# A change to a kernel

A Trainium2 kernel in raw Bass. Each change is traced through the code before it is run; then its result is given, and at the end why.

## The inputs

From the reference program:

~~~python
D_MODEL = 1024
BATCH = 1
SEQ = 1024
DEPTH = 2
GRID_W = 64
CTX_LEN = 256
ROPE_BASE = 10000.0
A_HEADS = 4
A_DQK = D_MODEL // (8 * A_HEADS)
A_DV = 2 * A_DQK
A_WIDTH = A_HEADS * A_DV
A_QK = A_HEADS * 2 * A_DQK
Q_BLOCK = 128
B_HEADS = 4
B_DK = D_MODEL // (4 * B_HEADS)
B_DV = D_MODEL // (4 * B_HEADS)
B_WIDTH = B_HEADS * B_DV
B_QK = B_HEADS * B_DK
RET_CHUNK = 128
RET_LOG_GAMMA = tuple(math.log(1.0 - 2.0 ** (-5 - h)) for h in range(B_HEADS))
C_GROUPS = 4
C_WIDTH = D_MODEL // 4
C_GW = C_WIDTH // C_GROUPS
POOL_WINDOWS = (2, 4, 8, 16)
D_WIDTH = D_MODEL // 4
CONV_K = 31
MIX_WIDTH = A_WIDTH + B_WIDTH + C_WIDTH + D_WIDTH
D_FF = ((8 * D_MODEL + 3 * 256 - 1) // (3 * 256)) * 256
COL_SIZES = (A_QK, A_WIDTH, B_QK, B_WIDTH, A_QK, B_QK, B_WIDTH, B_WIDTH, C_WIDTH, 2 * D_WIDTH)
CTX_COLS = A_QK + A_WIDTH + B_QK + B_WIDTH
IN_COLS = sum(COL_SIZES)
kernel_name = 'hybrid_diffusion_parallel_groups'
_drawn_inputs = setup_inputs
def setup_inputs(seed: int = 0) -> dict:
    key = jax.random.key(seed)
    ks = jax.random.split(key, 28)
    L, D = DEPTH, D_MODEL
    def nrm(k, shape, s):
        return jax.random.normal(k, shape, jnp.float32) * s
    def gain(k, shape):
        return 1.0 + 0.1 * jax.random.normal(k, shape, jnp.float32)
    return {
        'x': nrm(ks[0], (BATCH, SEQ, D), 1.0),
        'c': nrm(ks[1], (BATCH, D), 1.0),
        'ctx': nrm(ks[2], (BATCH, CTX_LEN, D), 1.0),
        'c_ctx': nrm(ks[3], (D,), 1.0),
        'w_ada': nrm(ks[4], (L, D, 6 * D), 0.5 * D ** -0.5),
        'b_ada': nrm(ks[5], (L, 6 * D), 0.02),
        'g_pre_mix': gain(ks[6], (L, D)),
        'g_post_mix': gain(ks[7], (L, D)),
        'g_pre_ffn': gain(ks[8], (L, D)),
        'g_post_ffn': gain(ks[9], (L, D)),
        'w_in': nrm(ks[10], (L, D, IN_COLS), D ** -0.5),
        'w_out': nrm(ks[11], (L, MIX_WIDTH, D), MIX_WIDTH ** -0.5),
        'lam_q1': nrm(ks[12], (L, A_DQK), 0.1),
        'lam_k1': nrm(ks[13], (L, A_DQK), 0.1),
        'lam_q2': nrm(ks[14], (L, A_DQK), 0.1),
        'lam_k2': nrm(ks[15], (L, A_DQK), 0.1),
        'g_subln': gain(ks[16], (L, A_DV)),
        'w_pool': nrm(ks[17], (L, C_GROUPS, C_GW, C_GW), C_GW ** -0.5),
        's_pool': 0.5 + 0.1 * jax.random.normal(ks[18], (L, C_WIDTH), jnp.float32),
        'conv_w': nrm(ks[19], (L, CONV_K, 1, D_WIDTH), CONV_K ** -0.5),
        'conv_b': nrm(ks[20], (L, D_WIDTH), 0.02),
        'conv_ln_g': gain(ks[21], (L, D_WIDTH)),
        'conv_ln_b': nrm(ks[22], (L, D_WIDTH), 0.02),
        'w_conv_out': nrm(ks[23], (L, D_WIDTH, D_WIDTH), D_WIDTH ** -0.5),
        'w_ffn_gate': nrm(ks[24], (L, D, D_FF), D ** -0.5),
        'w_ffn_up': nrm(ks[25], (L, D, D_FF), D ** -0.5),
        'w_ffn_down': nrm(ks[26], (L, D_FF, D), D_FF ** -0.5),
    }
def setup_inputs(seed=0):
    import zlib
    import numpy as np
    out = dict(_drawn_inputs(seed))
    spreads = {}
    factors = {'lam_q1': 26.857,
     'lam_k1': 5.361,
     'lam_q2': 8.0,
     'lam_k2': 200.0,
     'conv_b': 8.0,
     'conv_ln_g': 2.724,
     'conv_ln_b': 35.899,
     'g_subln': 3.816,
     's_pool': 3.522}
    for name, (base, spread) in spreads.items():
        noise = np.random.default_rng([zlib.crc32(name.encode()), seed]).standard_normal(out[name].shape)
        drawn = base * np.exp(spread * noise) if base else spread * noise
        out[name] = jnp.asarray(drawn.astype(out[name].dtype))
    for name, factor in factors.items():
        out[name] = (out[name] * factor).astype(out[name].dtype)
    return out
~~~

## The kernel

This version passes the check below. Parts that the changes do not touch are left out, as marked.

~~~python
import math
from contextlib import ExitStack
import numpy as np
import concourse.bass as bass
from concourse import mybir
ALU = mybir.AluOpType
ACT = mybir.ActivationFunctionType
AX = mybir.AxisListType
F32 = mybir.dt.float32
F16 = mybir.dt.float16
P = 128
D = 1024
KD = D // P
LAYERS = 2
CTX, LAT = 256, 1024
TOK = CTX + LAT
NTILE = TOK // P
CT = CTX // P
DFF = 2816
NF = DFF // P
FPARTS = (8, 6, 8)
NIN = 22
HA, DQ, DV = 4, 32, 64
HB, DK = 4, 64
TAPS, HALF = 31, 15
PADW = HALF + CTX + HALF + LAT + HALF
SEG = ((HALF, 0, CTX), (2 * HALF + CTX, CTX, LAT))
WS, XS = 64.0, 16.0
# ... lines 29 to 35 stand in the diff
SMALLS = {"g_pre": KD * 2, "g_post": KD * 2, "conv_w": 2 * TAPS, "conv_b": 2, "ln_g": 2, "ln_b": 2,
          "s_pool": 2, "g_sub": 1}
SM_AT = {}
_at = 0
# ... lines 40 to 43 left out
def spans(t0, t1=TOK):
    return [(a, min(a + 512, t1)) for a in range(t0, t1, 512)]
def halves(l):
    return ((0, 512), (512, TOK)) if l < LAYERS - 1 else ((CTX, 768), (768, TOK))
# ... lines 48 to 50 left out
        last = l == LAYERS - 1
        for first in (1, 3):
# ... lines 53 to 57 left out
STEPS = norm_steps()
H_STEPS = [s for s in STEPS if s[0] % 2 == 0]
Y_STEPS = [s for s in STEPS if s[0] % 2]
# ... lines 61 to 63 left out
def rows_before(inst, half):
    kind = Y_STEPS if inst % 2 else H_STEPS
    return KD * ([s[0] for s in kind].index(inst) + half)
class Chain:
    def __init__(self, eng, s):
        self.eng, self.s, self.base, self.k = eng, s, 0, 0
    def link(self, ins):
        ins.then_inc(self.s, 1)
        self.k += 1
        self.eng.wait_ge(self.s, self.base + self.k)
# ... lines 74 to 79 left out
def build(nc, a, out):
    with ExitStack() as ctx:
        def sb(name, shape, dt=F32):
            return ctx.enter_context(nc.sbuf_tensor(name, shape, dt))
        def sem(name):
            return ctx.enter_context(nc.semaphore(name))
        R = sb("R", [P, 32, TOK])
        X = sb("X", [P, 4 * PADW])
        stage = sb("stage", [P, 2, KD, P])
        whi = sb("whi", [P, 2, KD, P], F16)
        wlo = sb("wlo", [P, 2, KD, P], F16)
# ... lines 91 to 93 left out
        SW = sb("SW", [P, 768])
        T = sb("T", [P, 1024])
# ... lines 96 to 111 left out
        PS = ctx.enter_context(nc.psum_tensor("PS", [P, 8, 512], F32))
        R16 = R[:, :, :].rearrange("p r t -> p (r t)").bitcast(F16).rearrange("p (r t) -> p r t", r=32)
        PSF = PS[:, :, :].rearrange("p b t -> p (b t)")
        def hl(row, part, c0, c1):
            return R16[:, row, part * TOK + c0:part * TOK + c1]
        def hlr(row, n, part, c0, w):
            return R16[:, row:row + n, bass.ds(part * TOK + c0, w)]
        def slot(s, t0=0, t1=TOK):
# ... lines 120 to 125 left out
        def half_row(row, part, c0, c1, l):
            a0, a1 = next(h for h in halves(l) if h[0] <= c0 < h[1])
            at = 2 * a0 + part * (a1 - a0) - a0
            return R16[:, row, at + c0:at + c1]
# ... lines 130 to 161 left out
        ada_rows = SW[:, 512:640]
        pv_head, o_cols = PS[:, 7, 0:P], PS[:, 7, 256:512]
        headT = SW[:, 0:512].rearrange("p (h c) -> p h c", h=HA)
# ... lines 165 to 170 stand in the diff
            b_tab=32, gate_tanh=4, roped_ps=12, roped=12, d_tab=16,
            states_zero=1, tr_ps=NTILE, v_tok=NTILE, k_tok=NTILE, vw=NTILE, kv_ps=NTILE, state=NTILE - 1, kv_fwd=NTILE - 1,
            state_fwd=NTILE - 1,
# ... lines 174 to 185 stand in the diff
        ring_landed = [sem(f"ring_landed{j}") for j in range(3)]
        S |= {n: sem(n) for n in "scores nbias maxed exps w wt_ps wt pv pv_out".split()}
        X16 = X[:, :].bitcast(F16)
# ... lines 189 to 200 left out
        def stacks(l):
            return [(m, i, j, c0, c1) for m, (i, c0, c1) in enumerate(rotary(l)) for j in range(4)]
        def at(name, l):
            return PER_LAYER[name] * l
# ... lines 205 to 211 stand in the diff
            at = l * LAYER_UNITS
            for name, q, h, n, _ in stages():
                if (name, q, h) == (stage, part, half):
                    return at
                at += n
        def gemm_list():
            out_ = []
            for l in range(LAYERS):
                for _, _, _, n, K in stages():
                    out_ += [K] * n
            return out_
        UK = gemm_list()
# ... lines 224 to 229 stand in the diff
            return sum(t < NTILE - 1 for t in B_ORDER[:i + 1])
        def first_tok(l):
            return CTX if l == LAYERS - 1 else 0
        def segs(l):
            return SEG[1:] if first_tok(l) else SEG
        def ffn_passes(l):
            out_, done = [], 0
# ... lines 237 to 260 left out
        def heads_before(l, run, name):
            total = 0
            for x in range(l + 1):
                for kind, _, nt, nk in attend_runs(x):
                    if (x, kind) == (l, run):
                        return total
                    per = {"scores": 2, "exps": 2, "wt_ps": len(key_groups(nk)), "wt": len(key_groups(nk)),
# ... lines 268 to 281 left out
        ADA_FFN = 3 * KD
# ... lines 283 to 288 left out
        ADA_F0 = ada0(1) - ADA_FFN
# ... lines 290 to 294 left out
        def pairs(eng, n, body, start=0):
            for i in range(2 * start):
                body(i, i, 0)
            if n > 2 * start + 2:
                with eng.Fori(start, n // 2 - 1) as r:
                    for j in range(2):
                        body(2 * r + j, j, r)
            for j in range(2):
                body(n - 2 + j, j, n // 2 - 1)
        @block.sync
        def _(sp):
# ... lines 306 to 310 left out
            for name, dst in (("ident", ident), ("rtab", rtab)):
                sp.dma_start(dst[:, :], a[name]).then_inc(S["consts"], 16)
# ... lines 313 to 316 left out
                             ).then_inc(ada_landed[i % KD], 16)
            def modulation(i, j):
                sp.wait_ge(S["ada_used"], i + (ADA_F0 - 1))
# ... lines 320 to 325 stand in the diff
                    for j in range(2):
                        sp.dma_start(stage[:, j, 0:K, :], src[j]).then_inc(w_landed[j], 16)
                    start = 1
                if start == n // 2:
                    return
                with sp.Fori(start, n // 2) as r:
                    for j in range(2):
                        sp.wait_ge(S["w_lo"], 2 * r + (u0 + j - 1))
                        sp.dma_start(stage[:, j, 0:K, :], src[bass.ds(2 * r + j, 1)].rearrange("a p k m -> p (a k) m")
                                     ).then_inc(w_landed[j], 16)
                        if then:
                            then(r, j)
            for l in range(LAYERS):
# ... lines 339 to 372 left out
                                     ).then_inc(ring_landed[j], 16)
                stream(unit0(l, "out") + 2, KD - 2, KD, a["w_out"][l][2:KD])
                stream(unit0(l, "out", 0, 1), KD, KD, a["w_out"][l])
# ... lines 376 to 383 stand in the diff
                            sp.wait_ge(S["vec_ready"], 2)
                            sp.dma_start(bada[:, 0:ADA_FFN], a["b_ada"][:, ADA_F0:ADA_F0 + ADA_FFN]).then_inc(S["b_ada"], 16)
                            for j in range(2):
                                modulation(j, j)
                            stream(unit0(l, "gu", q, 1) + 2, 2 * nf - 2, KD, gu[2:2 * nf], lambda r, j: modulation(2 * r + (2 + j), j))
                            stream(unit0(l, "down", q), KD, nf, down, lambda r, j: modulation(2 * r + (2 * nf + j), j))
                        else:
# ... lines 391 to 398 stand in the diff
                for d in range(KD):
                    sp.wait_ge(S["h_rows"], rows_before(4 * LAYERS - 1, h) + d + 1)
                    sp.dma_start(out[d][:, a0 - CTX:a1 - CTX], R[:, H + d, a0:a1]).then_inc(S["out_done"], 16)
            sp.wait_ge(S["out_done"], 2 * 16 * KD)
# ... lines 403 to 409 stand in the diff
                def products(k, c0, c1):
                    for q, (w, part) in enumerate(((whi, 0), (whi, 1), (wlo, 0))):
                        row = hl(row0 + k, part, c0, c1) if half_of is None else half_row(row0 + k, part, c0, c1, half_of)
                        last = mm(slot(j, t0, t1)[:, c0 - t0:c1 - t0], w[:, j, k, :], row,
                                  start=(k == 0 and q == 0), stop=(k == K - 1 and q == 2))
                    return last
                if rows_from is None:
                    for c0, c1 in spans(t0, t1):
                        for k in range(K):
# ... lines 419 to 434 stand in the diff
                    pe.wait_ge(S["y_sq_used"], (KD - 1) * (Y_STEPS.index(STEPS[k]) + 1))
                else:
                    pe.wait_ge(S["h_sq_used"], (KD - 1) * (H_STEPS.index(STEPS[k]) + 1))
                for x in range((a1 - a0) // P):
                    last = mm(PS[:, 7, x:x + 1], xrow(0)[:, a0 + x * P:a0 + (x + 1) * P], ones[:, 0:1], start=True, stop=True)
                last.then_inc(S["sumsq"], 1)
            def spread(k):
                inst, a0, a1 = STEPS[k]
                pe.wait_ge(S["diag"], k + 1)
# ... lines 444 to 462 left out
            def ada_final(unit, dst):
                pe.wait_ge(S["ada_rows"], unit + (evacuated(0) + 1))
                mm(dst, ada_rows, pick, start=True, stop=True).then_inc(S["ada_done"], 1)
            def ffn_modulation(i, j, turn):
                if not (isinstance(i, int) and i == 0):
# ... lines 468 to 473 stand in the diff
                NG, keys, done = len(groups), nk * P, tiles_before(l, run)
                def scores(r, h, c, shape=None):
                    n = 4 * r + h
                    if not (isinstance(r, int) and n == 0):
                        pe.wait_ge(s("exps"), 2 * n + (c - 1) + before("exps"))
                    if shape is not None:
                        modulation_end(*shape)
                    if c and NG == 3 and not (isinstance(r, int) and n < 2):
                        pe.wait_ge(s("wt"), NG * n - NG + before("wt"))
# ... lines 483 to 487 left out
                def turn(r, h, p):
                    n = 4 * r + h
                    k0, m = groups[p]
# ... lines 491 to 501 left out
                def values(r, h, p):
                    n = 4 * r + h
                    k0, m = groups[p]
# ... lines 505 to 515 left out
                def modulation(r, h):
                    for i in ada_step(l, run, h):
                        j = i % ADA_SLOTS[l]
                        pe.wait_ge(ring_landed[j], 16 * (l + 1) * r + (LAT // P * 16 * l + 16 * (i // ADA_SLOTS[l] + 1)))
                        ada_part(PS[:, 7, P:2 * P], ring[j])
# ... lines 521 to 594 left out
            for l in range(LAYERS):
# ... lines 596 to 762 left out
                for q, nf, h, a0, a1, done in ffn_passes(l):
                    n = 2 * nf
                    if q == 0 and h == 0:
                        for i in range(n):
                            gemm_unit(unit0(l, "gu") + i, i % 2, KD, U, x0, rows_before(4 * l + 2, 0) if i == 0 else None, x1, l)
# ... lines 768 to 784 stand in the diff
                        norm_hook(i, OUT_SLOTS[0] if l < LAYERS - 1 else LAST_SLOTS, step_of(4 * l + 3, 0))
                pe.wait_ge(S["slot_free"], unit0(l + 1, "in"))
                k = step_of(4 * l + 3, 1)
# ... lines 788 to 793 left out
        def _(act):
            A = nc.scalar.activation
            own = Chain(act, S["act_own"])
            def hi_part(v, j, K):
                act.wait_ge(w_landed[j], 8 * v + (16 - 8 * j))
# ... lines 799 to 808 stand in the diff
                        hi_part(nxt, 1 - j, UK[u0 + 1])
                    act.wait_ge(S["units"], nxt)
                    evac(i, j, r)
                pairs(act, n, body)
            def ada_out(unit, src):
                act.wait_ge(S["ada_used"], unit + 1)
                A(ada_rows, src, ACT.Copy).then_inc(S["ada_rows"], 1)
# ... lines 816 to 829 left out
            def modulated(k, d):
# ... lines 831 to 833 left out
                row = wrow(d)
# ... lines 835 to 851 left out
            def attend(l, run, t_first, nt, nk):
                s, before = (lambda n: S[n]), (lambda n: heads_before(l, run, n))
                groups = key_groups(nk)
                NG, keys, done = len(groups), nk * P, tiles_before(l, run)
# ... lines 856 to 942 left out
            for l in range(LAYERS):
# ... lines 944 to 1063 left out
                for q, nf, h, a0, a1, done in ffn_passes(l):
                    def ffn_evac(i, j, r):
# ... lines 1066 to 1080 left out
                    def down_evac(i, j, r):
                        if q == 0:
                            A(R[:, bass.ds(Y + i, 1), t0:], slot(j, t0), ACT.Copy, scale=UNS).then_inc(S["slot_free"], 1)
                    def with_rows(evac, first):
                        if l or q:
                            return evac
                        def f(i, j, r):
# ... lines 1088 to 1096 stand in the diff
                            u = unit0(l, "down", q, half) + i
                            if u + 1 < len(UK):
                                hi_part(u + 1, 1 - i % 2, UK[u + 1])
                            if half:
                                norm_slot(i, OUT_SLOTS[0] if l < LAYERS - 1 else LAST_SLOTS, k3)
                            act.wait_ge(S["slot_free"], u + 1)
# ... lines 1103 to 1112 left out
        def _(dve):
            TS, TT, STT = nc.vector.tensor_scalar, nc.vector.tensor_tensor, nc.vector.scalar_tensor_tensor
            RED = nc.vector.tensor_reduce
            own = Chain(dve, S["dve_own"])
            def lo_part(v, j, K):
# ... lines 1118 to 1127 stand in the diff
                        lo_part(nxt, 1 - j, UK[u0 + 1])
                    evac(i, j, r)
                pairs(dve, n, body)
            def inverse_root(k):
                inst, a0, a1 = STEPS[k]
                n = (a1 - a0) // P
                dve.wait_ge(S["sumsq"], k + 1)
                TS(per_tok[:, 0, 0:n], PS[:, 7, 0:n], 1.0 / D, 1e-6, ALU.mult, ALU.add).then_inc(S["mean_sq"], 1)
                dve.wait_ge(S["root"], k + 1)
# ... lines 1137 to 1165 left out
            def add_rows(k, row0, rows):
                inst, a0, a1 = STEPS[k]
                l, norm = inst // 4, inst % 4 // 2
                def scale(d):
# ... lines 1170 to 1310 left out
            for l in range(LAYERS):
# ... lines 1312 to 1342 left out
                    def f(i, j, r):
                        for x in range(taps):
                            tap(1, taps * i + (first_tap + x))
# ... lines 1346 to 1460 left out
                def gated(n):
                    tok = slice((n + tq) * P, (n + tq + 1) * P)
                    dve.wait_ge(S["yt_ps"], at("yt_ps", l) + n + 1)
                    gates = R[:, G + 6:G + 10, tok]
                    own.link(TT(gates, PS[:, 3, :].rearrange("p (j t) -> p j t", j=4), gates, ALU.mult))
                    TT(gates[:, 0:2, :], gates[:, 0:2, :], gates[:, 2:4, :], ALU.add).then_inc(S["yb_sum"], 1)
# ... lines 1467 to 1492 left out
                for v in range(A_UNITS):
                    lo_part(u0 + 16 + v + 1, (v + 1) % 2, KD)
                    for m, (i, c0, c1) in enumerate(rotary(l)):
                        if i != v - 1:
                            continue
                        w, row = c1 - c0, arow(i)
# ... lines 1499 to 1525 left out
                for q, nf, h, a0, a1, done in ffn_passes(l):
                    def ffn_evac(i, j, r):
# ... lines 1528 to 1543 left out
                        continue
                    def down_evac(i, j, r):
                        if q:
                            dve.wait_ge(S["units"], i + (unit0(l, "down", q) + 1))
# ... lines 1548 to 1560 stand in the diff
                            if u + 1 < len(UK):
                                lo_part(u + 1, 1 - i % 2, UK[u + 1])
                            if half:
                                norm_slot(i, OUT_SLOTS[0] if l < LAYERS - 1 else LAST_SLOTS, k3, Y)
                            dve.wait_ge(S["units"], u + 1)
                            row = R[:, Y + i, b0:b1]
                            STT(row, slot(i % 2, b0, b1), UNS, row, ALU.mult, ALU.add).then_inc(S["slot_free"], 1)
                k = step_of(4 * l + 3, 1)
                inverse_root(k)
                add_rows(k, Y, range(KD))
# ... lines 1571 to 1574 left out
        def _(pool):
            TT = nc.gpsimd.tensor_tensor
            own = Chain(pool, S["pool_own"])
            def add_square(k, d):
                inst, a0, a1 = STEPS[k]
                ready, used, n = ("y_sq_ready", "y_sq_used", Y_STEPS.index(STEPS[k])) if inst % 2 else \
# ... lines 1581 to 1587 left out
            def root(k):
# ... lines 1589 to 1607 left out
            for l in range(LAYERS):
                t0 = first_tok(l)
                u0 = unit0(l, "in")
# ... lines 1611 to 1621 left out
                for j in range(2):
                    pool.wait_ge(S["slot_free"], u0 + 3 + j)
                    src = Gpad[:, 2 + j, :]
# ... lines 1625 to 1645 left out
                for run, t_first, nt, nk in attend_runs(l):
                    done = tiles_before(l, run)
                    with pool.Fori(0, nt) as r:
                        pool.wait_ge(S["o_var"], r + (done + 1))
# ... lines 1650 to 1653 left out
                    add_square(k1, d)
                for i in range(KD):
                    norm_slot(i, OUT_SLOTS[l], k1)
# ... lines 1657 to 1662 stand in the diff
                for i in range(KD):
                    norm_slot(i, OUT_SLOTS[0] if l < LAYERS - 1 else LAST_SLOTS, k3)
                    add_square(k, i)
# ... lines 1666 to 1670 left out
def _tables():
    f = np.float32
    tok = np.arange(LAT)
    row, col = (tok // 64).astype(f), (tok % 64).astype(f)
    def rope(d):
        nf = d // 4
        inv = (f(10000.0) ** (-np.arange(nf, dtype=f) / f(nf))).astype(f)
# ... lines 1678 to 1725 left out
    tokens = np.concatenate([i["ctx"][0], i["x"][0]])
# ... lines 1727 to 1736 left out
    for q, nf in enumerate(FPARTS):
# ... lines 1738 to 1764 left out
~~~

## The check

Each version is built for the chip and then run in the instruction-level simulator with its race detector on. The run must end, and the outputs must be finite and agree with the reference within bounds. A version can fail by a data race, a semaphore race, a deadlock, NaN or inf, wrong values, a read of memory that it has not written, or a refusal by the build. The simulator fills memory that was never written with NaN and refuses most reads of bytes that still belong to an earlier tile.

## Change 1, to the kernel above

~~~diff
--- before.py
+++ after.py
@@ -29,7 +29,7 @@
 UNS = 1.0 / (WS * XS)
 H, U, G, Y = 0, 8, 16, 24
 CD_UNITS, B_UNITS, A_UNITS = 6, 10, 6
-LAYER_UNITS = NIN + 2 * KD + 2 * (NF + FPARTS[0]) + KD * (len(FPARTS) + 1)
+LAYER_UNITS = NIN + 2 * KD + 4 * FPARTS[0] + KD * (len(FPARTS) + 1)
 LAM_INIT = [0.8 - 0.6 * math.exp(-0.3 * l) for l in range(LAYERS)]
 LOG_GAMMA = [math.log(1.0 - 2.0 ** (-5 - h)) for h in range(HB)]
 SCORE = DQ ** -0.5 / (XS * XS)
@@ -165,6 +165,7 @@
         cross = rtab[:, 0:8]
         wend = rtab[:, 8:16]
         g128 = rtab[:, 16:18]
+        PAIRS = KD // 2
         PER_LAYER = dict(
             cd_tab=64, pads_zero=1, glu=2, conv=TAPS * 4, pooled=2, pool_ps=6, pool_hi=6, pool_done=6,
             mean_ps=1, centered=2, cd_sq=2, var_ps=1, ln_root=1, zed=2, zed_tanh=2, silu=2, pw_ps=6, pw_hi=6, pw_done=6,
@@ -174,12 +175,17 @@
             sc_ps=NTILE, masked=NTILE, y_ps=NTILE, y_mid=NTILE, y_sq=NTILE, y_var=NTILE, y_pow=NTILE, y_norm=NTILE,
             yt_ps=NTILE, yb_sum=NTILE, yb_hi=NTILE, yb_done=NTILE,
             a_tab=64, perm_ps=12, rot=12, rot_hi=12, rot_lo=12, stk_ps=48, stk_act=24, stk_dve=24,
-            vt_ps=NTILE, vt_done=NTILE, g_tanh=NF + FPARTS[0], ffn_hi=NF + FPARTS[0], ffn_lo=NF + FPARTS[0])
+            vt_ps=NTILE, vt_done=NTILE, g_tanh=2 * FPARTS[0], ffn_hi=2 * FPARTS[0], ffn_lo=2 * FPARTS[0],
+            t_sum=4 * PAIRS, t_hi=4 * PAIRS, t_lo=4 * PAIRS,
+            s_sum=4 * (NF - FPARTS[0]), s_hi=7 * (NF - FPARTS[0]), s_lo=7 * (NF - FPARTS[0]), s_done=7 * (NF - FPARTS[0]),
+            s_first=NF - FPARTS[0], s_read=7 * (NF - FPARTS[0]), s_tanh=2 * (NF - FPARTS[0]),
+            s_prod=3 * (NF - FPARTS[0]), s_half=2 * (NF - FPARTS[0]), s_low=2 * (NF - FPARTS[0]))
         S = {n: sem(n) for n in
              ("consts smalls b_ada csil c_tanh lam_dots lam_exp ada_used ada_rows ada_done pick vec_ready small_const w_hi w_lo units "
-              "slot_free act_own dve_own pool_own h_in out_done y_sq_ready y_sq_used h_sq_ready h_sq_used sumsq mean_sq root diag spread inv u_scaled u_hi u_done h_rows "
+              "slot_free act_own dve_own pool_own h_in out_done y_sq_ready y_sq_used h_sq_ready h_sq_used sumsq mean_sq root diag spread inv u_scaled u_hi u_done h_rows h_saved h_back "
               "o_ps o_sum o_var o_pow o_norm ot_ps ot_hi ot_done").split()}
         S |= {n: sem(n) for n in PER_LAYER}
+        gu_landed = [sem(f"gu_landed{j}") for j in range(2)]
         ada_landed = [sem(f"ada_landed{i}") for i in range(KD)]
         w_landed = [sem(f"w_landed{j}") for j in range(2)]
         ffn_ring_landed = [sem(f"ffn_ring_landed{j}") for j in range(2)]
@@ -205,7 +211,7 @@
         def stages():
             out_ = [("in", 0, 0, NIN, KD), ("out", 0, 0, KD, KD), ("out", 0, 1, KD, KD)]
             for q, nf in enumerate(FPARTS):
-                out_ += [("gu", q, h, 2 * nf, KD) for h in ((0, 1) if q == 0 else (0,))]
+                out_ += [("gu", q, h, 2 * nf, KD) for h in ((0, 1) if q == 0 else ())]
                 out_ += [("down", q, h, KD, nf) for h in ((0, 1) if q == len(FPARTS) - 1 else (0,))]
             return out_
         def unit0(l, stage, part=0, half=0):
@@ -224,6 +230,49 @@
         assert len(UK) == LAYERS * LAYER_UNITS
         def row_lat(l, after_mix=True):
             return CTX if l == LAYERS - 1 else 0
+        h_save = nc.dram_tensor("h_save", (KD, P, TOK), F32, kind="Internal").ap()
+        R_H16 = R16[:, H:H + KD, :].rearrange("p r t -> p (r t)")
+        R_Y = R[:, Y:Y + KD, :].rearrange("p r t -> p (r t)")
+        def half_tok(l):
+            return (TOK - first_tok(l)) // 2
+        def pieces(l):
+            if first_tok(l):
+                return [(0, 512, (halves(l)[0][0], halves(l)[1][0]))]
+            return [(0, 256, (0, 256)), (256, 384, (512, 896))]
+        def piece_in(l, n):
+            return [(o, w, cols[n]) for o, w, cols in pieces(l)]
+        def t_item(l, i, part):
+            w = half_tok(l)
+            return R_H16[:, bass.ds(2 * w * i + w * part, w)]
+        def t_row(l, i):
+            return R_Y[:, bass.ds(half_tok(l) * i, half_tok(l))]
+        PRODUCTS = (0, "t2", "t3", "t1", "t4", 2, 3)
+        READ = (None, 1, 2, 4, 5, 6, 7)
+        S_SUMS = X[:, 3200:3200 + 2048].rearrange("p (s k m) -> p s k m", s=4, k=PAIRS)
+        S_OF = {1: 1, 2: 2, 3: 0, 6: 3}
+        S_RAW = {0: (0, 0), 4: (1, PAIRS), 5: (0, PAIRS)}
+        def s_temp(l, n):
+            return (X[:, 640 * n:640 * n + 640], T[:, 0:640], SW[:, 0:640])[max(n - 3, 0)][:, 0:half_tok(l)]
+        def s_slot(nf, t):
+            return t % 4 if t < 2 or nf % 4 == 0 else (t + 2) % 4
+        def s_bank(nf, t, o, w):
+            at = 1024 * s_slot(nf, t) + (512 if o else 0)
+            return PSF[:, at:at + w]
+        def s_place(nf, t):
+            x = s_slot(nf, t)
+            return x // 2, PAIRS * (x % 2)
+        def s_base(l, q, per):
+            return per * (l * (NF - FPARTS[0]) + sum(FPARTS[1:q]))
+        def s_ahead(nf, t):
+            n = 7 * nf
+            if nf % 4 == 0:
+                first, then = ((2, 3), ()) if t == 0 else ((t + 3,), ())
+            else:
+                first, then = {0: ((), (2,)), 1: ((), (3, 4))}.get(t, ((t + 3,), ()))
+            return [x for x in first if x < n], [x for x in then if x < n]
+        def s_free(nf, t):
+            before = [x for x in range(t) if s_slot(nf, x) == s_slot(nf, t)]
+            return before[-1] if before else None
         block = ctx.enter_context(nc.Block())
         B_ORDER = [1, 0] + list(range(NTILE - 1, CT - 1, -1))
         def fwd_products(i):
@@ -320,6 +369,9 @@
                 sp.dma_start(ffn_ring[j].rearrange("p (k m) -> p k m", k=KD),
                              a["w_ada"][bass.ds(i + ADA_F0, 1)].rearrange("a p k m -> p (a k) m")
                              ).then_inc(ffn_ring_landed[j], 16)
+            def stream_one(u, K, src):
+                sp.wait_ge(S["w_lo"], u - 1)
+                sp.dma_start(stage[:, u % 2, 0:K, :], src).then_inc(w_landed[u % 2], 16)
             def stream(u0, n, K, src, then=None):
                 start = 0
                 if u0 == 0:
@@ -376,8 +428,12 @@
                 f0 = 0
                 for q, nf in enumerate(FPARTS):
                     gu, down = a["w_gu"][l][2 * f0:2 * (f0 + nf)], a[f"w_down{q}"][l]
-                    stream(unit0(l, "gu", q), 2 * nf, KD, gu)
                     if q == 0:
+                        stream(unit0(l, "gu", q), 10, KD, gu[0:10])
+                        sp.wait_ge(S["h_rows"], rows_before(4 * l + 1, 1) + KD)
+                        for d in range(KD):
+                            sp.dma_start(h_save[d], R[:, H + d, :]).then_inc(S["h_saved"], 16)
+                        stream(unit0(l, "gu", q) + 10, 2 * nf - 10, KD, gu[10:2 * nf])
                         stream(unit0(l, "gu", q, 1), 2, KD, gu[0:2])
                         if l == 0:
                             sp.wait_ge(S["u_done"], rows_before(4, 0))
@@ -391,8 +447,27 @@
                             stream(unit0(l, "gu", q, 1) + 2, 2 * nf - 2, KD, gu[2:2 * nf])
                             stream(unit0(l, "down", q), KD, nf, down)
                     else:
-                        stream(unit0(l, "down", q), KD, nf, down)
-                        if q == len(FPARTS) - 1:
+                        u = unit0(l, "down", q)
+                        for p in range(nf):
+                            for j in range(2):
+                                if p == 0:
+                                    sp.wait_ge(S["w_lo"], u - 1 + j)
+                                else:
+                                    sp.wait_ge(S["s_lo"], s_base(l, q, 7) + 7 * p - 1)
+                                    sp.wait_ge(S["s_sum"], s_base(l, q, 4) + 4 * p)
+                                sp.dma_start(stage[:, j, :, :], gu[2 * p + j]).then_inc(gu_landed[j], 16)
+                        sp.wait_ge(S["s_lo"], s_base(l, q, 7) + 7 * nf - 1)
+                        sp.wait_ge(S["s_sum"], s_base(l, q, 4) + 4 * nf)
+                        if q < len(FPARTS) - 1:
+                            stream(u, KD, nf, down)
+                        else:
+                            stream(u, 2, nf, down[0:2])
+                            sp.wait_ge(S["s_done"], s_base(l, q, 7) + 7 * nf)
+                            sp.wait_ge(S["h_saved"], 16 * KD * (l + 1))
+                            for d in range(2, KD):
+                                stream_one(u + d, nf, down[d])
+                                for x in ((0, 1), (2,), (3,), (4,), (5,), (6, 7))[d - 2]:
+                                    sp.dma_start(R[:, H + x, :], h_save[x]).then_inc(S["h_back"], 16)
                             stream(unit0(l, "down", q, 1), KD, nf, down)
                     f0 += nf
             for h, (a0, a1) in enumerate(halves(LAYERS - 1)):
@@ -403,7 +478,7 @@
         @block.tensor
         def _(pe):
             mm = nc.tensor.matmul
-            def gemm_unit(u, j, K, row0, t0, rows_from=None, t1=TOK, half_of=None):
+            def gemm_unit(u, j, K, row0, t0, rows_from=None, t1=TOK, half_of=None, ready=("u_done", 1)):
                 pe.wait_ge(S["w_lo"], u + 1)
                 if not (isinstance(u, int) and u < 2):
                     pe.wait_ge(S["slot_free"], u - 1)
@@ -419,16 +494,19 @@
                             last = products(k, c0, c1)
                 else:
                     for k in range(K):
-                        pe.wait_ge(S["u_done"], rows_from + k + 1)
+                        pe.wait_ge(S[ready[0]], rows_from + ready[1] * (k + 1))
                         for c0, c1 in spans(t0, t1):
                             last = products(k, c0, c1)
                 last.then_inc(S["units"], 1)
-            def gemm(u0, n, K, row0, t0, then=lambda i, j, r: None, rows_from=None, t1=TOK, half_of=None):
+            def gemm(u0, n, K, row0, t0, then=lambda i, j, r: None, rows_from=None, t1=TOK, half_of=None, first_unit=None):
                 def body(i, j, r):
                     first = isinstance(i, int) and i == 0
+                    if first and first_unit is not None:
+                        first_unit()
+                        return
                     gemm_unit(i + u0, j, K, row0, t0, rows_from if first else None, t1, half_of)
                     then(i, j, r)
-                pairs(pe, n, body, start=int(u0 == 0 or rows_from is not None))
+                pairs(pe, n, body, start=int(u0 == 0 or rows_from is not None or first_unit is not None))
             def per_token(k):
                 inst, a0, a1 = STEPS[k]
                 if inst % 2:
@@ -468,6 +546,39 @@
                     ada_final(i + (ADA_F0 - 1), PSF[:, bass.ds(2 * i + (7 * 512 - 2), 2)])
                 pe.wait_ge(ffn_ring_landed[j], 16 * turn + 16)
                 ada_part(PS[:, 6, 0:P], ffn_ring[j])
+            def strassen(l, q, nf):
+                u = unit0(l, "down", q)
+                done, read = s_base(l, q, 7), s_base(l, q, 7)
+                pe.wait_ge(S["t_lo"], at("t_lo", l + 1))
+                for t in range(7 * nf):
+                    p, b = divmod(t, 7)
+                    tokens = PRODUCTS[b]
+                    pe.wait_ge(S["s_lo"], done + t + 1)
+                    prev = s_free(nf, t)
+                    if prev is None:
+                        pe.wait_ge(S["slot_free"], u - 1 if t == 0 else u)
+                        if s_slot(nf, t) == 3 and l == 0 and q == 1:
+                            pe.wait_ge(S["vec_ready"], 3)
+                    elif prev % 7 == 0:
+                        pe.wait_ge(S["s_first"], s_base(l, q, 1) + prev // 7 + 1)
+                    else:
+                        pe.wait_ge(S["s_read"], read + 7 * (prev // 7) + READ[prev % 7])
+                    j, k0 = s_place(nf, t)
+                    for k in range(PAIRS):
+                        for x, (w, part) in enumerate(((whi, 0), (whi, 1), (wlo, 0))):
+                            for o, n, cols in pieces(l):
+                                if isinstance(tokens, str):
+                                    row = t_item(l, 4 * k + int(tokens[1]) - 1, part)[:, o:o + n]
+                                else:
+                                    c = cols[tokens % 2]
+                                    row = half_row(U + k + (PAIRS if tokens >= 2 else 0), part, c, c + n, l)
+                                last = mm(s_bank(nf, t, o, n), w[:, j, k0 + k, :], row,
+                                          start=(k == 0 and x == 0), stop=(k == PAIRS - 1 and x == 2))
+                    last.then_inc(S["s_done"], 1)
+            def down_first(l, q, nf, t0, t1):
+                pe.wait_ge(S["s_read"], s_base(l, q, 7) + 7 * (nf - 1) + READ[4])
+                gemm_unit(unit0(l, "down", q), 0, nf, G, t0, s_base(l, q, 2), t1, ready=("s_low", 2))
+                pe.wait_ge(S["s_read"], s_base(l, q, 7) + 7 * nf)
             def attend(l, run, t_first, nt, nk):
                 s, before = (lambda n: S[n]), (lambda n: heads_before(l, run, n))
                 groups = key_groups(nk)
@@ -768,17 +879,22 @@
                             norm_hook(i, GATE_SLOTS, step_of(4 * l + 1, 1))
                         continue
                     with_ada = l == 0 and q == 0
-                    gemm(unit0(l, "gu", q, h), n, KD, U, a0,
-                         *([ffn_modulation] if with_ada else []), t1=a1, half_of=l,
-                         **({} if q else {"rows_from": rows_before(4 * l + 2, 1)}))
-                    pe.wait_ge(S["ffn_lo"], at("ffn_lo", l) + done + nf)
+                    if q:
+                        strassen(l, q, nf)
+                    else:
+                        gemm(unit0(l, "gu", q, h), n, KD, U, a0,
+                             *([ffn_modulation] if with_ada else []), t1=a1, half_of=l,
+                             rows_from=rows_before(4 * l + 2, 1))
+                        pe.wait_ge(S["ffn_lo"], at("ffn_lo", l) + 2 * nf)
                     if q < last_q:
                         gemm(unit0(l, "down", q), KD, nf, G, t0,
-                             *([lambda i, j, r: ffn_modulation(i + 2 * nf, j, r + nf)] if with_ada else []))
+                             *([lambda i, j, r: ffn_modulation(i + 2 * nf, j, r + nf)] if with_ada else []),
+                             first_unit=(lambda: down_first(l, q, nf, t0, TOK)) if q else None)
                         if with_ada:
                             ada_final(ada0(1) - 1, PSF[:, 7 * 512 + 2 * ADA_FFN - 2:7 * 512 + 2 * ADA_FFN])
                         continue
-                    for i in range(KD):
+                    down_first(l, q, nf, x0, x1)
+                    for i in range(1, KD):
                         gemm_unit(unit0(l, "down", q) + i, i % 2, nf, G, x0, None, x1)
                     for i in range(KD):
                         gemm_unit(unit0(l, "down", q, 1) + i, i % 2, nf, G, y0, None, y1)
@@ -799,10 +915,66 @@
                 if not (isinstance(v, int) and v < 2):
                     act.wait_ge(S["units"], v - 1)
                 A(whi[:, j, 0:K, :], stage[:, j, 0:K, :], ACT.Copy, scale=WS).then_inc(S["w_hi"], 1)
-            def units(u0, n, evac):
+            def block_hi(l, q, nf, t):
+                p, b = divmod(t, 7)
+                prev = s_free(nf, t)
+                if prev is not None:
+                    act.wait_ge(S["s_done"], s_base(l, q, 7) + prev + 1)
+                else:
+                    act.wait_ge(S["units"], unit0(l, "down", q) - (1 if t < 2 else 0))
+                j, k0 = s_place(nf, t)
+                if b in S_OF:
+                    act.wait_ge(S["s_sum"], s_base(l, q, 4) + 4 * p + S_OF[b] + 1)
+                    w = S_SUMS[:, S_OF[b], :, :]
+                else:
+                    x, k = S_RAW[b]
+                    act.wait_ge(gu_landed[x], 16 * (s_base(l, q, 1) + p + 1))
+                    w = stage[:, x, k:k + PAIRS, :]
+                A(whi[:, j, k0:k0 + PAIRS, :], w, ACT.Copy, scale=-WS if b == 4 else WS).then_inc(S["s_hi"], 1)
+            def strassen(l, q, nf):
+                done, read, prod, low = s_base(l, q, 7), s_base(l, q, 7), s_base(l, q, 3), s_base(l, q, 2)
+                def gate_tanh(p, n):
+                    act.wait_ge(S["s_read"], read + 7 * p + 6 + n)
+                    if p:
+                        act.wait_ge(S["s_low"], low + 2 * p - 1 + n)
+                    A(s_temp(l, 4 + n), s_temp(l, n), ACT.Tanh, scale=UNS * 0.5).then_inc(S["s_tanh"], 1)
+                def half_hi(p, n):
+                    act.wait_ge(S["s_prod"], prod + 3 * p + 2 + n)
+                    for o, w, c in piece_in(l, n):
+                        last = A(hl(G + p, 0, c, c + w), s_temp(l, 4 + n)[:, o:o + w], ACT.Copy)
+                    last.then_inc(S["s_half"], 1)
+                for t in range(7 * nf):
+                    p, b = divmod(t, 7)
+                    first, then = s_ahead(nf, t)
+                    for x in first:
+                        block_hi(l, q, nf, x)
+                    if t == 7 * nf - 1:
+                        act.wait_ge(S["s_done"], done + 7 * nf - 2)
+                        u = unit0(l, "down", q)
+                        hi_part(u, 0, UK[u])
+                    if b == 0:
+                        if p:
+                            gate_tanh(p - 1, 1)
+                            half_hi(p - 1, 0)
+                        act.wait_ge(S["s_done"], done + t + 1)
+                        for o, w, _ in pieces(l):
+                            last = A(s_temp(l, 0)[:, o:o + w], s_bank(nf, t, o, w), ACT.Copy)
+                        last.then_inc(S["s_first"], 1)
+                    if b == 1 and p:
+                        half_hi(p - 1, 1)
+                    if b == 6:
+                        gate_tanh(p, 0)
+                    for x in then:
+                        block_hi(l, q, nf, x)
+                gate_tanh(nf - 1, 1)
+                half_hi(nf - 1, 0)
+                half_hi(nf - 1, 1)
+            def units(u0, n, evac, after=None):
                 def body(i, j, r):
                     nxt = u0 + i + 1
-                    if isinstance(i, int):
+                    if isinstance(i, int) and i == n - 1 and after is not None:
+                        after()
+                    elif isinstance(i, int):
                         if nxt < len(UK):
                             hi_part(nxt, 1 - j, UK[nxt])
                     else:
@@ -1088,9 +1260,22 @@
                             evac(i, j, r)
                             ada_out(i + (ADA_F0 + first), PS[:, 6, 0:P])
                         return f
-                    units(unit0(l, "gu", q, h), 2 * nf, with_rows(ffn_evac, 0))
+                    def with_sums(evac):
+                        def f(i, j, r):
+                            evac(i, j, r)
+                            act.wait_ge(S["t_sum"], i + (at("t_sum", l) + 1))
+                            A(t_item(l, i, 0), t_row(l, i), ACT.Copy).then_inc(S["t_hi"], 1)
+                        return f
+                    def first_blocks():
+                        for t in range(2):
+                            block_hi(l, q + 1, FPARTS[q + 1], t)
+                    if q:
+                        strassen(l, q, nf)
+                    else:
+                        act.wait_ge(S["h_saved"], 16 * KD * (l + 1))
+                        units(unit0(l, "gu", q, h), 2 * nf, with_rows(with_sums(ffn_evac), 0))
                     if q < last_q:
-                        units(unit0(l, "down", q), KD, with_rows(down_evac, 2 * nf))
+                        units(unit0(l, "down", q), KD, with_rows(down_evac, 2 * nf), first_blocks)
                         continue
                     for half, (b0, b1) in enumerate(halves(l)):
                         for i in range(KD):
@@ -1118,10 +1303,83 @@
                 dve.wait_ge(S["w_hi"], v + 1)
                 STT(wlo[:, j, 0:K, :], stage[:, j, 0:K, :], WS, whi[:, j, 0:K, :],
                     ALU.mult, ALU.subtract).then_inc(S["w_lo"], 1)
-            def units(u0, n, evac, wait=True):
+            def block_lo(l, q, nf, t):
+                b = t % 7
+                dve.wait_ge(S["s_hi"], s_base(l, q, 7) + t + 1)
+                j, k0 = s_place(nf, t)
+                if b in S_OF:
+                    w = S_SUMS[:, S_OF[b], :, :]
+                else:
+                    x, k = S_RAW[b]
+                    w = stage[:, x, k:k + PAIRS, :]
+                STT(wlo[:, j, k0:k0 + PAIRS, :], w, -WS if b == 4 else WS, whi[:, j, k0:k0 + PAIRS, :],
+                    ALU.mult, ALU.subtract).then_inc(S["s_lo"], 1)
+            def strassen(l, q, nf):
+                done, read, prod, low = s_base(l, q, 7), s_base(l, q, 7), s_base(l, q, 3), s_base(l, q, 2)
+                def gather(t, dst, src, after):
+                    p, b = divmod(t, 7)
+                    dve.wait_ge(S["s_done"], done + t + 1)
+                    if after:
+                        dve.wait_ge(S["s_read"], read + 7 * p + after)
+                    else:
+                        dve.wait_ge(S["s_first"], s_base(l, q, 1) + p + 1)
+                    for o, w, _ in pieces(l):
+                        last = TT(s_temp(l, dst)[:, o:o + w], s_temp(l, src)[:, o:o + w], s_bank(nf, t, o, w), ALU.add)
+                    last.then_inc(S["s_read"], 1)
+                def gated(p, n):
+                    dve.wait_ge(S["s_tanh"], low + 2 * p + 1 + n)
+                    last = STT(s_temp(l, 4 + n), s_temp(l, 4 + n), 1.0, s_temp(l, n), ALU.add, ALU.mult)
+                    if n == 0:
+                        last.then_inc(S["s_prod"], 1)
+                        dve.wait_ge(S["s_prod"], prod + 3 * p + 1)
+                    else:
+                        own.link(last)
+                    dve.wait_ge(S["s_read"], read + 7 * p + (4, 5)[n == 0])
+                    STT(s_temp(l, 4 + n), s_temp(l, 4 + n), 2.0 ** -17, s_temp(l, (2, 3)[n]), ALU.mult, ALU.mult
+                        ).then_inc(S["s_prod"], 1)
+                def half_lo(p, n):
+                    dve.wait_ge(S["s_half"], low + 2 * p + 1 + n)
+                    for o, w, c in piece_in(l, n):
+                        last = TT(hl(G + p, 1, c, c + w), s_temp(l, 4 + n)[:, o:o + w], hl(G + p, 0, c, c + w), ALU.subtract)
+                    last.then_inc(S["s_low"], 1)
+                for t in range(7 * nf):
+                    p, b = divmod(t, 7)
+                    first, then = s_ahead(nf, t)
+                    for x in first:
+                        block_lo(l, q, nf, x)
+                    if t == 7 * nf - 1:
+                        u = unit0(l, "down", q)
+                        lo_part(u, 0, UK[u])
+                    if b == 0 and p:
+                        half_lo(p - 1, 0)
+                        gated(p - 1, 1)
+                    if b == 1:
+                        gather(t, 1, 0, 0)
+                        if p:
+                            half_lo(p - 1, 1)
+                    if b == 2:
+                        gather(t, 2, 1, 1)
+                    if b == 3:
+                        gather(t, 3, 2, 2)
+                        gather(t, 1, 1, 1)
+                    if b == 4:
+                        gather(t, 2, 2, 3)
+                    if b == 5:
+                        gather(t, 0, 0, 0)
+                    if b == 6:
+                        gated(p, 0)
+                        gather(t, 1, 1, 4)
+                    for x in then:
+                        block_lo(l, q, nf, x)
+                half_lo(nf - 1, 0)
+                gated(nf - 1, 1)
+                half_lo(nf - 1, 1)
+            def units(u0, n, evac, after=None):
                 def body(i, j, r):
                     nxt = u0 + i + 1
-                    if isinstance(i, int):
+                    if isinstance(i, int) and i == n - 1 and after is not None:
+                        after()
+                    elif isinstance(i, int):
                         if nxt < len(UK):
                             lo_part(nxt, 1 - j, UK[nxt])
                     else:
@@ -1548,13 +1806,27 @@
                             row = R[:, bass.ds(Y + i, 1), t0:]
                             STT(row, slot(j, t0).rearrange("p (a t) -> p a t", a=1), UNS, row,
                                 ALU.mult, ALU.add).then_inc(S["slot_free"], 1)
-                    units(unit0(l, "gu", q, h), 2 * nf, ffn_evac)
+                    def with_sums(evac):
+                        def f(i, j, r):
+                            evac(i, j, r)
+                            dve.wait_ge(S["t_hi"], i + (at("t_hi", l) + 1))
+                            TT(t_item(l, i, 1), t_row(l, i), t_item(l, i, 0), ALU.subtract).then_inc(S["t_lo"], 1)
+                        return f
+                    def first_blocks():
+                        for t in range(2):
+                            block_lo(l, q + 1, FPARTS[q + 1], t)
+                    if q:
+                        strassen(l, q, nf)
+                    else:
+                        units(unit0(l, "gu", q, h), 2 * nf, with_sums(ffn_evac))
                     if q < last_q:
-                        units(unit0(l, "down", q), KD, down_evac)
+                        units(unit0(l, "down", q), KD, down_evac, first_blocks)
+                        if l == 0 and q == 0:
+                            modulation(2, ADA_F0, ADA_FFN, 7 * 512)
                         continue
                     if l == 0:
-                        modulation(2, ADA_F0, ADA_FFN, 7 * 512)
                         dve.wait_ge(S["vec_ready"], 3)
+                    dve.wait_ge(S["h_back"], 16 * KD * (l + 1))
                     for half, (b0, b1) in enumerate(halves(l)):
                         for i in range(KD):
                             u = unit0(l, "down", q, half) + i
@@ -1657,6 +1929,45 @@
                     add_square(step_of(4 * l + 1, 1), i)
                 for i in range(2 * FPARTS[0]):
                     norm_slot(i, GATE_SLOTS, step_of(4 * l + 1, 1))
+                pool.wait_ge(S["u_done"], rows_before(4 * l + 2, 1) + KD)
+                for k in range(PAIRS):
+                    for m in range(4):
+                        dst = t_row(l, 4 * k + m)
+                        for o, w, (c1, c2) in pieces(l):
+                            row = lambda r, part, c: half_row(U + k + (PAIRS if r else 0), part, c, c + w, l)
+                            d = dst[:, o:o + w]
+                            if m == 0:
+                                own.link(TT(d, row(0, 0, c2), row(0, 0, c1), ALU.subtract))
+                                own.link(TT(d, d, row(0, 1, c2), ALU.add))
+                                last = TT(d, d, row(0, 1, c1), ALU.subtract)
+                            elif m == 1:
+                                own.link(TT(d, row(1, 0, c2), t_row(l, 4 * k)[:, o:o + w], ALU.subtract))
+                                last = TT(d, d, row(1, 1, c2), ALU.add)
+                            elif m == 2:
+                                own.link(TT(d, row(1, 0, c2), row(0, 0, c2), ALU.subtract))
+                                own.link(TT(d, d, row(1, 1, c2), ALU.add))
+                                last = TT(d, d, row(0, 1, c2), ALU.subtract)
+                            else:
+                                own.link(TT(d, t_row(l, 4 * k + 1)[:, o:o + w], row(1, 0, c1), ALU.subtract))
+                                last = TT(d, d, row(1, 1, c1), ALU.subtract)
+                        last.then_inc(S["t_sum"], 1)
+                        if m < 2:
+                            pool.wait_ge(S["t_sum"], at("t_sum", l) + 4 * k + m + 1)
+                for q in range(1, len(FPARTS)):
+                    nf, sums = FPARTS[q], s_base(l, q, 4)
+                    for p in range(nf):
+                        a11, a12, a21, a22 = (stage[:, j, k:k + PAIRS, :] for j in range(2) for k in (0, PAIRS))
+                        s1, s2, s3, s4 = (S_SUMS[:, x, :, :] for x in range(4))
+                        for j in range(2):
+                            pool.wait_ge(gu_landed[j], 16 * (s_base(l, q, 1) + p + 1))
+                        TT(s1, a21, a22, ALU.add).then_inc(S["s_sum"], 1)
+                        pool.wait_ge(S["s_sum"], sums + 4 * p + 1)
+                        TT(s2, s1, a11, ALU.subtract).then_inc(S["s_sum"], 1)
+                        TT(s3, a11, a21, ALU.subtract).then_inc(S["s_sum"], 1)
+                        pool.wait_ge(S["s_sum"], sums + 4 * p + 2)
+                        if p:
+                            pool.wait_ge(S["s_lo"], s_base(l, q, 7) + 7 * p)
+                        TT(s4, a12, s2, ALU.subtract).then_inc(S["s_sum"], 1)
                 for d in range(KD):
                     add_square(k3, d)
                 k = step_of(4 * l + 3, 1)
~~~

### Trace

1. Hunks in order.
- `LAYER_UNITS` becomes 22+16+32+32 = 102.
- `PER_LAYER` gains the `t_*` and `s_*` counts; `h_saved`, `h_back` and `gu_landed` are new semaphores.
- `stages()` drops the gate/up units for q≥1.
- Helpers: `h_save` in DRAM, `t_item` over the H rows, `t_row` over the Y rows, `S_SUMS` and `s_temp` in X, T and SW, and `s_slot`/`s_bank`/`s_place`.
- SP: `stream_one`; the save of H at q=0; block loads on `gu_landed`; the restore of H among the last part's down loads.
- PE: `ready`, `first_unit`, `strassen`, `down_first`.
- ACT: `block_hi`, `strassen`, `after` in `units`, `with_sums`, a wait on `h_saved`.
- DVE: the counterparts, plus a wait on `h_back`; `modulation(2, ...)` moves to q=0.
- Pool: sums of tokens into Y, sums of weights into `S_SUMS`.

2. Is the algebra right? Weights: a11 and a12 are the two K halves of gate, a21 and a22 those of up. The Pool forms s1=a21+a22, s2=s1-a11, s3=a11-a21, s4=a12-s2. Tokens: t1=B12-B11, t2=B22-t1, t3=B22-B12, t4=t2-B21, each with its fp16 low parts added. Products b0..b6 are a11·B11, s2·t2, s3·t3, s1·t1, -a22·t4, a12·B21, s4·B22. Temps: temp1=b0+b1, temp2=temp1+b2, temp3=temp2+b3, temp1+=b3, temp2+=b4, temp0+=b5, temp1+=b6. That gives gate in temps 0 and 1 and up in temps 2 and 3, which is Winograd's form. `gated` pairs 0 with 2 and 1 with 3. The values agree.

3. Do the regions fit? X holds 4·1325 = 5300 columns. Temps 0..3 end at 2560 and `S_SUMS` ends at 5248. `t_item` needs 16·2·640 = 20480 fp16, exactly eight H rows of 2560. `t_row` needs 16·640 = 10240, exactly eight Y rows. `s_bank` puts 256 and 384 columns (layer 0) or 512 (layer 1) into banks of 512. All fit.

4. Slot reuse in `strassen` for nf=6. t=0,1 take slots 0,1, then t=2→0, 3→1, 4→2, 5→3, 6→0. PE before t=2 waits on `s_first` (prev=0), and before t=6 on `s_read` ≥ base+2 (prev=2). ACT's `block_hi(2)` follows its own copy of t=0 and waits `s_done` ≥ base+1. t=40 and 41 lie in slots 2 and 3, both with j=1, so `hi_part(u, 0, ...)` after `s_done` ≥ 7nf-2 overwrites no weights still in use. For nf=8, t=54 and 55 are again slots 2 and 3. Per p, `s_read` rises by 1+1+2+1+1+1 = 7, matching READ.

5. Temps between trips. ACT rewrites temp0 at b0 of p after `half_hi(p-1, 0)`, which waits `s_prod` ≥ 3(p-1)+2, a later DVE event than the read of temp0. `gate_tanh(p, n)` waits `s_low` ≥ low+2p-1+n, so temps 4 and 5 are free. DVE rewrites temp1 at b1 after the linked op in `gated(p-1, 1)`. These close.

6. Stage buffers. SP's load p waits `s_lo` ≥ 7p-1 and `s_sum` ≥ 4p. Block 6 is the only one outstanding and it reads `S_SUMS[3]`, not `stage`; the Pool guards that row with `s_lo` ≥ 7p before s4. This closes.

7. Saving H. SP streams ten units, then waits for `h_rows`. Whether the norm rows finish before unit 10 is needed depends on `GATE_SLOTS`, which is left out, so nothing is concluded. The overwriting of H by `t_item` waits for `h_saved` on ACT, and DVE writes after `t_hi`.

8. Restoring H at q=2, the last part. Let u = `unit0(l, "down", 2)`. SP runs:
- `stream(u, 2, nf, down[0:2])`: unit u waits `w_lo` ≥ u-1, unit u+1 waits `w_lo` ≥ u.
- the waits on `s_done` and `h_saved`.
- d=2: `stream_one(u + 2, ...)` waits `w_lo` ≥ u+1, then restores rows 0 and 1, so `h_back` rises by 32.
- d=3: `stream_one(u + 3, ...)` does `sp.wait_ge(S["w_lo"], u - 1)` with its own u, that is `w_lo` ≥ u+2; only after this is row 2 restored.

9. Who raises `w_lo` to u+1 and u+2? `lo_part(v)` increments once per unit, and `gemm_unit` waits `u + 1` for unit u. In DVE's `strassen`, at t=7nf-1, `lo_part(u, 0, UK[u])` gives u+1. So d=2 passes. The value u+2 needs `lo_part(u+1)`. Does DVE issue it inside `strassen`? After that call come only `gated`, `gather` and `half_lo`, with no further `lo_part`. The next is in the last loop, at half=0, i=0: `lo_part(u + 1, 1 - i % 2, UK[u + 1])`.

10. What stands ahead of that loop on DVE? Printed without a gap: `if l == 0: dve.wait_ge(S["vec_ready"], 3)`, then `dve.wait_ge(S["h_back"], 16 * KD * (l + 1))`, then `for half, ...`. For l=0 the threshold is 128. SP has issued two restores, so `h_back` can be at most 32. SP waits at d=3 for `w_lo` ≥ u+2; DVE waits for `h_back` ≥ 128 before producing it. Could another source help? `h_back` is incremented only in SP's d loop. `w_lo` is raised only by DVE, and every unit before u is already counted in the u+1. The SP queue cannot reach later restores past its blocked wait. The cycle is closed on every schedule.

11. Is the off-by-one in the threshold real? The body of `stream` waits `w_lo` ≥ 2r+u0+j-1 for unit u0+2r+j, the same formula as `stream_one`. Unit u+3 reuses stage slot 1 of unit u+1, so it truly needs `lo_part(u+1)`.

12. ACT and PE at that moment: ACT can run `hi_part(u+1)`, as unit u+1 was loaded, then waits for `slot_free` ≥ u+1. PE completes unit u and waits for `w_lo` ≥ u+2. Neither releases DVE.

13. Remaining places. For layer 0, `modulation(2, ...)` now follows the q=0 down evacuations, and PE waits `vec_ready` ≥ 3 before first writing slot 3 (banks 6 and 7) at q=1, so the modulation columns in bank 7 are read first. Pool operands are all in SBUF: `stage`, X, Y and U. `down_first` waits `s_read` for block 4 of the last p before writing slot 0, and `s_low` per row. No earlier fault shows in the printed lines.

14. Weighing. The wait cycle between SP and DVE in the last feed-forward part of layer 0 is certain. A fault in hidden lines (`GATE_SLOTS`, the use of X in `ffn_evac`) is only possible. The forecast is a hang: SP on `w_lo` ≥ u+2, DVE on `h_back` ≥ 128.

Verdict before the run: it deadlocks (chance of passing: 3 in 100).

### Result

The version deadlocked.

~~~text
DeadlockException: Deadlock detected!
simulate(): machine quiescent with 7 timeline(s) still parked — deadlock:
  Core 0: SP waits for DVE, DVE waits for SP.
  The program has branches, so an instruction said to be still to come may never run.
  Core 0: SP is stuck at I-577 (DMACopy, kernel.py:374): w_lo (Sem114) is 87 and must be >= 88. DVE I-22712 (TensorScalarPtr, kernel.py:1304) would add 1, but comes 1 instruction after I-22711, where DVE is stuck; 96 more instructions would add to it.
  Core 0: DVE is stuck at I-22711 (EventSemaphore, just before kernel.py:1304): h_back (Sem137) is 32 and must be >= 128. SP I-578 (DMACopy, kernel.py:470) would add 16, but comes 1 instruction after I-577, where SP is stuck; 13 more instructions would add to it.
  Core 0: PL is stuck at I-25616 (TensorTensor, kernel.py:1859): y_sq_ready (Sem122) is 16 and must be >= 18. ACT I-18077 (Activation, kernel.py:1226) would add 1, but ACT is stuck at it; 47 more instructions would add to it.
  Core 0: ACT is stuck at I-18077 (Activation, kernel.py:1226): slot_free (Sem116) is 86 and must be >= 87. DVE I-22714 (TensorScalarPtr, kernel.py:1839) would add 1, but comes 2 instructions after I-22711, where DVE is stuck; 97 more instructions would add to it.
  Core 0: PE is stuck at I-9455 (EventSemaphore, just before kernel.py:488): w_lo (Sem114) is 87 and must be >= 88. DVE I-22712 (TensorScalarPtr, kernel.py:1304) would add 1, but comes 1 instruction after I-22711, where DVE is stuck; 96 more instructions would add to it.
~~~

## Trying a fix

Steps 8 to 10 found it: SP stands at `w_lo` 87 of 88, DVE one instruction before that increment at `h_back` 32 of 128. The repair must defer DVE's added `h_back` wait to the second half, whose norm updates H; the first half touches only Y.

~~~diff
--- before.py
+++ after.py
@@ -1827,6 +1827,7 @@
                     if l == 0:
                         dve.wait_ge(S["vec_ready"], 3)
-                    dve.wait_ge(S["h_back"], 16 * KD * (l + 1))
                     for half, (b0, b1) in enumerate(halves(l)):
+                        if half:
+                            dve.wait_ge(S["h_back"], 16 * KD * (l + 1))
                         for i in range(KD):
                             u = unit0(l, "down", q, half) + i
~~~

With u = 86, the first half raises `w_lo` to u+9. SP's last restoring step, d=7, needs only u+6, so all eight restores are issued before the moved wait, which still precedes `norm_slot`. No count or space changes. The open risks are layer 1, which this run never reached, and left-out norm lines that might touch H or the scratch columns earlier. A pass is likelier than not. Chance of passing: 77 in 100.

The patched version passed the check.

The pass confirms that the cycle is gone and that nothing behind it fails the check in either layer; the patched version was not run on a chip. The patch cures the fault: all eight restores are still awaited before DVE's first `norm_slot` in this loop. Of the work ahead of that call, only `lo_part` of the second half's first step still stands behind the wait, and a wait directly before `norm_slot` would spare that. The wait on DVE was not the only place to break the cycle, as the "must" above has it: the order of SP's restores and loads was another. That this norm updates H rests on left-out lines.

## Why change 1 failed

The rule comes from the code: SP and DVE each issue in order, so neither may wait for a count that the other raises only after a count that the waiting queue itself raises later. Before the change H stayed in SBUF, and DVE had no restore to await before its last down loop. A chip would hang too: the debugging page of the Trainium skill lists unsatisfiable semaphore waits as a cause of hangs.

The trace in hindsight. Steps 8 to 10 decided it, and their values hold. Step 12's ACT and PE waits are also the reported ones; it did not mention Pool, which the message shows stuck behind ACT. Step 7 left the save of H open because of the left-out `GATE_SLOTS`; the first run got past it for layer 0, and the patched version's pass settles it for both layers. The possible hidden fault that step 14 weighed did not appear. The pass agrees with the arithmetic and regions of steps 2 to 6, whose lines the patched version keeps.

To carry over. When a queue interleaves restores with loads that are throttled by a consumer's progress, compare the count the consumer waits for with the number of restores the producer can issue before it needs that consumer's next increment.
